# A change to a kernel

A Trainium2 kernel in raw Bass. Each change is traced through the code before it is run; then its result is given, and at the end why.

## The inputs

From the reference program:

~~~python
D_MODEL = 1024
BATCH = 1
SEQ = 1024
DEPTH = 2
GRID_W = 64
CTX_LEN = 256
EPS = 1e-6
NEG_INF = -1e30
HEAD_DIM = 64
N_Q_HEADS = (D_MODEL // 2) // HEAD_DIM
N_KV_HEADS = N_Q_HEADS // 4
Q_GROUP = N_Q_HEADS // N_KV_HEADS
WINDOW = 128
BLOCK = 128
ROPE_BASE = 10000.0
ATT_WIDTH = N_Q_HEADS * HEAD_DIM
KV_WIDTH = N_KV_HEADS * HEAD_DIM
GM_WIDTH = D_MODEL // 2
GM_GROUPS = 8
GM_GROUP_DIM = GM_WIDTH // GM_GROUPS
CHUNK = 128
Q_END = ATT_WIDTH
KV_END = Q_END + 2 * KV_WIDTH
IN_WIDTH = KV_END + 2 * GM_WIDTH
MIX_WIDTH = ATT_WIDTH + GM_WIDTH
POOL_SIZES = (2, 4, 8, 16)
POOL_GROUPS = len(POOL_SIZES)
POOL_GROUP_DIM = D_MODEL // POOL_GROUPS
D_FF_DENSE = 256 * ((8 * D_MODEL // 3 + 255) // 256)
N_EXPERTS = 8
TOP_K = 2
D_FF_EXPERT = 7 * D_MODEL // 2
N_EVEN = (DEPTH + 1) // 2
N_ODD = DEPTH // 2
kernel_name = "hybrid_window_gmlp_pool_moe_dit"
_drawn_inputs = setup_inputs
def setup_inputs(seed: int = 0) -> dict:
    key = jax.random.key(seed)
    ks = jax.random.split(key, 24)
    D = D_MODEL
    f32 = jnp.float32
    nrm = lambda k, shp, s: jax.random.normal(k, shp, f32) * s
    return {
        "x": nrm(ks[0], (BATCH, SEQ, D), 1.0),
        "c": nrm(ks[1], (BATCH, D), 1.0),
        "ctx": nrm(ks[2], (BATCH, CTX_LEN, D), 1.0),
        "c_ctx": nrm(ks[3], (D,), 1.0),
        "w_ada": nrm(ks[4], (DEPTH, D, 6 * D), D ** -0.5),
        "b_ada": nrm(ks[5], (DEPTH, 6 * D), 0.02),
        "w_in": nrm(ks[6], (N_EVEN, D, IN_WIDTH), D ** -0.5),
        "attn_sink": nrm(ks[7], (N_EVEN, N_Q_HEADS), 1.0),
        "gm_gain": 1.0 + nrm(ks[8], (N_EVEN, GM_WIDTH), 0.1),
        "gm_w_s": nrm(ks[9], (N_EVEN, GM_GROUPS, CHUNK, CHUNK), CHUNK ** -0.5),
        "gm_b_s": 1.0 + nrm(ks[10], (N_EVEN, GM_GROUPS, CHUNK), 0.1),
        "w_out": nrm(ks[11], (N_EVEN, MIX_WIDTH, D), MIX_WIDTH ** -0.5),
        "ffn_w_gate": nrm(ks[12], (N_EVEN, D, D_FF_DENSE), D ** -0.5),
        "ffn_w_up": nrm(ks[13], (N_EVEN, D, D_FF_DENSE), D ** -0.5),
        "ffn_w_down": nrm(ks[14], (N_EVEN, D_FF_DENSE, D), D_FF_DENSE ** -0.5),
        "pool_w": nrm(ks[15], (N_ODD, POOL_GROUPS, POOL_GROUP_DIM, POOL_GROUP_DIM), POOL_GROUP_DIM ** -0.5),
        "pool_scale": 1.0 + nrm(ks[16], (N_ODD, D), 0.1),
        "router_w": nrm(ks[17], (N_ODD, D, N_EXPERTS), D ** -0.5),
        "moe_w_gate": nrm(ks[18], (N_ODD, N_EXPERTS, D, D_FF_EXPERT), D ** -0.5),
        "moe_w_up": nrm(ks[19], (N_ODD, N_EXPERTS, D, D_FF_EXPERT), D ** -0.5),
        "moe_w_down": nrm(ks[20], (N_ODD, N_EXPERTS, D_FF_EXPERT, D), D_FF_EXPERT ** -0.5),
        "final_gain": 1.0 + nrm(ks[21], (D,), 0.1),
    }
def setup_inputs(seed=0):
    import zlib
    import numpy as np
    out = dict(_drawn_inputs(seed))
    spreads = {}
    factors = {'attn_sink': 31.127}
    for name, (base, spread) in spreads.items():
        noise = np.random.default_rng([zlib.crc32(name.encode()), seed]).standard_normal(out[name].shape)
        drawn = base * np.exp(spread * noise) if base else spread * noise
        out[name] = __import__('jax').numpy.asarray(drawn.astype(out[name].dtype))
    for name, factor in factors.items():
        out[name] = (out[name] * factor).astype(out[name].dtype)
    return out
~~~

## The kernel

This version passes the check below. Parts that the changes do not touch are left out, as marked.

~~~python
from contextlib import ExitStack
import numpy as np
import concourse.bass as bass
from concourse import mybir
P = 128
D = 1024
SEQ = 1024
CTX_LEN = 256
DEPTH = 2
GRID_W = 64
EPS = 1e-6
NEG_INF = -1e30
HEAD = 64
Q_HEADS = D // 2 // HEAD
KV_WIDTH = Q_HEADS // 4 * HEAD
Q_END = Q_HEADS * HEAD
KV_END = Q_END + 2 * KV_WIDTH
# ... lines 18 to 29 left out
KD = D // P
# ... lines 31 to 33 left out
FB = CHUNK_FF // P
TOKENS = 512
TILES_PASS = TOKENS // P
EARLY_TILES = 3
# ... lines 38 to 44 stand in the diff
LISTED_TILES = SLOT_TILES + TILES_PASS
def constants():
    f = np.float32
    out = {"ident": np.eye(P, dtype=f), "ones": np.ones((P, P), f)}
# ... lines 49 to 80 left out
    def sem(name):
        used.append(nc.alloc_semaphore(f"{phase}_{name}"))
        return used[-1]
    ctx.callback(clear)
    return sem
def modulation_phase(nc, mod, dram, keep, first_load):
    F, R = mybir.dt.float32, mybir.dt.float32r
    ACT, ALU = mybir.ActivationFunctionType, mybir.AluOpType
    ctx = ExitStack()
    with ctx:
        def sb(n, s, d=F):
            return ctx.enter_context(nc.sbuf_tensor(f"mod_{n}", s, d))
        def ps(n, s):
            bank = ctx.enter_context(nc.psum_tensor(f"mod_{n}_ps", [P, 512], F))
# ... lines 95 to 97 left out
        sem = phase_semaphores(nc, ctx, "mod")
# ... lines 99 to 144 left out
        def _(pe):
# ... lines 146 to 155 left out
            def columns(n):
# ... lines 157 to 256 left out
def projection_phase(nc, w_in, w_ada, dram, keep):
    F, R = mybir.dt.float32, mybir.dt.float32r
    ACT, ALU = mybir.ActivationFunctionType, mybir.AluOpType
    ctx = ExitStack()
    with ctx:
        def sb(n, s, d=F):
            return ctx.enter_context(nc.sbuf_tensor(f"proj_{n}", s, d))
        def ps(n, s):
            bank = ctx.enter_context(nc.psum_tensor(f"proj_{n}_ps", [P, 512], F))
# ... lines 266 to 268 left out
        sem = phase_semaphores(nc, ctx, "proj")
        W = 256
# ... lines 271 to 306 left out
        def _(sp):
            rows = w_in.rearrange("a (k p) f -> p (a k) f", p=P)
            for i, piece in enumerate(PIECES):
# ... lines 310 to 312 left out
                at = {"q0": 0, "q1": W, "kv": Q_END, "u0": KV_END, "u1": KV_END + W, "v0": KV_END + 2 * W,
# ... lines 314 to 322 left out
        def _(pe):
# ... lines 324 to 344 left out
            for u, (i, t) in enumerate(UNITS):
# ... lines 346 to 350 left out
                for k in range(KD):
                    wh, wl = w_hi[i % 2][:, k, :], w_lo[i % 2][:, k, :]
# ... lines 353 to 408 left out
        def _(dve):
# ... lines 410 to 418 left out
            def rotate(u, t, heads):
# ... lines 420 to 424 left out
                halves = "p (h a s f) -> p h a s f"
# ... lines 426 to 499 left out
def attention_phase(nc, sink, w_ada, b_ada, gm, dram, keep):
    F, R = mybir.dt.float32, mybir.dt.float32r
    ACT, ALU, AX = mybir.ActivationFunctionType, mybir.AluOpType, mybir.AxisListType
    ctx = ExitStack()
    with ctx:
# ... lines 505 to 508 left out
        sem = phase_semaphores(nc, ctx, "att")
# ... lines 510 to 547 left out
        def _(sp):
# ... lines 549 to 557 left out
            def load_gating():
                sp.dma_start(w_s[:, :, :], gm["w_s"].rearrange("a g t s -> t (a g) s")).then_inc(w_s_ld, 16)
                sp.dma_start(gain[:, :], gm["gain"][0, :].partition_broadcast(P)).then_inc(gain_ld, 16)
                at = 0
# ... lines 562 to 577 left out
        def _(pe):
            def score(s):
                n, h = STEPS[s]
                first, last, at = band(n)
# ... lines 582 to 606 left out
            def value(g, quarter):
# ... lines 608 to 610 left out
                cols = slice(side * HEAD, (side + 1) * HEAD)
# ... lines 612 to 617 left out
                for odd, m in parts[quarter * len(parts) // 4:(quarter + 1) * len(parts) // 4]:
                    at, tile = tiles[m]
# ... lines 620 to 764 left out
def mixer_output_phase(nc, gm, ffn_w, dram, keep):
    F, R = mybir.dt.float32, mybir.dt.float32r
    ACT, ALU = mybir.ActivationFunctionType, mybir.AluOpType
    ctx = ExitStack()
    with ctx:
        def sb(n, s, d=F):
            return ctx.enter_context(nc.sbuf_tensor(f"mix_{n}", s, d))
        def ps(n, s):
            bank = ctx.enter_context(nc.psum_tensor(f"mix_{n}_ps", [P, 512], F))
# ... lines 774 to 776 left out
        sem = phase_semaphores(nc, ctx, "mix")
# ... lines 778 to 782 left out
        first = ctx.enter_context(nc.sbuf_tensor("mix_first", [VEC_ROWS, 2, P], F, side="right"))
# ... lines 784 to 799 left out
        y_ps = [ps(f"y{i}", [P, 512]) for i in range(4)]
# ... lines 801 to 818 left out
        def _(sp):
# ... lines 820 to 825 left out
            for t in range(TX):
# ... lines 827 to 830 left out
                if t == 1:
# ... lines 832 to 834 left out
                    halves = dram["pool_mod"].rearrange("v (h d) -> (v h) d", h=2)
# ... lines 836 to 849 left out
        def _(pe):
# ... lines 851 to 882 left out
            def first_tile(b):
                pe.wait_ge(w_split, b + 1)
                pe.wait_ge(cat_split, 1 + b * KB // 4)
                for k in range(b * KB, (b + 1) * KB):
                    for half in range(2):
                        bank, cols = y_ps[half], slice(half * 512, (half + 1) * 512)
# ... lines 889 to 893 left out
            def project(t):
# ... lines 895 to 899 left out
                for half in range(2):
# ... lines 901 to 904 left out
                    cols = slice(half * 512, (half + 1) * 512)
# ... lines 906 to 973 left out
        def _(dve):
# ... lines 975 to 979 left out
            def gate(g):
                cols = slice(g * HEAD, (g + 1) * HEAD)
# ... lines 982 to 991 left out
            def columns():
                dve.wait_ge(col_mm, 1)
                for i, (layer, vector) in enumerate(REST_VECTORS):
                    if vector >= 3:
                        cols = keep["ffn_cols"] if layer == 0 else keep["moe_cols"]
# ... lines 997 to 1000 left out
            def add(t):
                dve.wait_ge(y_mm, t + 1)
                if t:
                    dve.wait_ge(x_ok, t)
                for half in range(2):
                    x = dve.tensor_tensor(gated[:, half * 512:(half + 1) * 512], y_ps[2 * (t % 2) + half][:, :],
                                          keep["gate0"][:, half * 512:(half + 1) * 512], ALU.mult)
                x.then_inc(y_read, 1)
                dve.wait_ge(y_read, t + 1)
                dve.wait_ge(x_ld[t % 2], 16 * (t // 2 + 1))
                dve.tensor_tensor(x_new[t % 2][:, :], gated[:, :], x_new[t % 2][:, :], ALU.add).then_inc(x_ok, 1)
# ... lines 1012 to 1043 left out
def pool_phase(nc, pool_scale, router_w, ident, dram, keep):
    F, R = mybir.dt.float32, mybir.dt.float32r
    ACT, ALU = mybir.ActivationFunctionType, mybir.AluOpType
    ctx = ExitStack()
    with ctx:
        def sb(n, s, d=F):
            return ctx.enter_context(nc.sbuf_tensor(f"pool_{n}", s, d))
        def ps(n, s):
            bank = ctx.enter_context(nc.psum_tensor(f"pool_{n}_ps", [P, 512], F))
# ... lines 1053 to 1055 left out
        sem = phase_semaphores(nc, ctx, "pool")
# ... lines 1057 to 1059 left out
        GD = D // G
# ... lines 1061 to 1074 left out
        E = N_EXPERTS
# ... lines 1076 to 1080 left out
        y_ps = [ps(f"y{i}", [P, 512]) for i in range(4)]
# ... lines 1082 to 1095 left out
        h_rounded, h_split, tables_ok, band_ok = sem("h_rounded"), sem("h_split"), sem("tables_ok"), sem("band_ok")
# ... lines 1097 to 1118 left out
        def _(pe):
            def difference(t):
# ... lines 1121 to 1127 left out
                for g in range(G):
                    cols = slice(g * GD, (g + 1) * GD)
                    at = g * GD % 512
# ... lines 1131 to 1148 left out
            def project(t):
# ... lines 1150 to 1152 left out
                for g in range(G):
                    bank = y_ps[2 * (t % 2) + g * GD // 512]
                    at = g * GD % 512
# ... lines 1156 to 1265 left out
        def _(dve):
# ... lines 1267 to 1304 left out
            for t in range(TX):
# ... lines 1306 to 1321 left out
                for half in range(2):
                    cols = slice(half * 512, (half + 1) * 512)
# ... lines 1324 to 1360 left out
def routing_phase(nc, dram, keep):
    F, I = mybir.dt.float32, mybir.dt.int32
    ACT, ALU, AX = mybir.ActivationFunctionType, mybir.AluOpType, mybir.AxisListType
    ctx = ExitStack()
    with ctx:
        def sb(n, s, d=F):
            return ctx.enter_context(nc.sbuf_tensor(f"route_{n}", s, d))
        def ps(n, s):
            bank = ctx.enter_context(nc.psum_tensor(f"route_{n}_ps", [P, 512], F))
# ... lines 1370 to 1372 left out
        sem = phase_semaphores(nc, ctx, "route")
        E = N_EXPERTS
        before = sb("before", [P, P])
# ... lines 1376 to 1400 left out
        half_of, halves = sb("half_of", [P, TOKENS // ROUND]), sb("halves", [P, E, TOKENS // ROUND])
# ... lines 1402 to 1550 left out
            dve.tensor_copy(keep["table"][:, :, :], table_f[0:1, :, :])
# ... lines 1552 to 1556 left out
    F, I = mybir.dt.float32, mybir.dt.int32
# ... lines 1558 to 1562 left out
        sem = phase_semaphores(nc, ctx, "out")
# ... lines 1564 to 1608 left out
def expert_mlp_phase(nc, name, shape, weights, columns, ident, rows_of, y_rows, table, aside=None, gate_row=None, results=None, y_out=None, x_rows=None, early=None, pooled=None, x2=None, pool_mod=None):
    F, R = mybir.dt.float32, mybir.dt.float32r
    ACT, ALU, AX = mybir.ActivationFunctionType, mybir.AluOpType, mybir.AxisListType
    passes, C = shape
    gate_w, up_w, down_w = weights
    ctx = ExitStack()
    with ctx:
# ... lines 1616 to 1622 left out
        sem = phase_semaphores(nc, ctx, name)
# ... lines 1624 to 1627 left out
        d_hi = [sb(f"d_hi{i}", [P, FB, D], R) for i in range(2)]
        d_lo, raw_d = zip(*(in_place(f"d_lo{i}", [P, FB, D]) for i in range(2)))
# ... lines 1630 to 1638 left out
        h_full = sb("h_full", [P, FB, TOKENS])
        x_full = h_full
        h = [sb(f"h{i}", [P, FB, 2, TOKENS], R) for i in range(2)]
        y_t = sb("y_t", [P, KD, TOKENS])
# ... lines 1643 to 1646 left out
        y_ps = [ps(f"y{i}") for i in range(4)]
# ... lines 1648 to 1653 left out
                sem(n) for n in ("pool_x_ld", "pool_mod_ld", "pool_sq", "pool_root", "pool_ready", "pool_scaled", "pool_h"))
            pool_h_in, pool_square, pool_shift, pool_scale = x_rows, y_out[:, 1, :], y_out[:, 2, :], y_out[:, 3, :]
        y_stored = [sem(f"y_st{t}") for t in range(TILES_PASS)]
        g_rounded, u_rounded, d_rounded = (sem(n) for n in ("g_rnd", "u_rnd", "d_rnd"))
# ... lines 1658 to 1670 stand in the diff
            if table is not None or p:
                eng.wait_ge(y_stored[t], p * 16 + S0)
        weighed = sem("weighed") if table is not None else None
        scattered = sem("scattered") if table is not None else None
        def weight_at(t):
            return 1.0 if table is None else results.weight_now[:, t:t + 1]
        W0, U0, X0, H0, Y0, A0, T0, O0 = 1, 2 * FB, KD, FB, 2 * KD, 4, KD, TILES_PASS
        block = ctx.enter_context(nc.Block())
        def each_pass(eng, body):
            if table is None:
                for p in range(passes):
                    body(p)
                return
            with eng.Fori(0, passes) as p:
                width_no = eng.value_load(table[0:1, 1, bass.ds(p, 1)], min_val=0, max_val=len(WIDTHS))
                with eng.If(width_no > 0):
                    body(p)
                    eng.nop()
        def each_width(eng, who, body):
# ... lines 1690 to 1699 left out
            def tree(first, last):
# ... lines 1701 to 1708 left out
                if last - first == 1:
                    with nc.body(f"{node(first, last)}_else", valid_engines=this):
# ... lines 1711 to 1713 left out
            def load_width(p):
                nc.regs_mov(chosen, eng.value_load(table[0:1, 1, bass.ds(p, 1)], min_val=0, max_val=len(WIDTHS)))
            nc.regs_mov(counter, 0)
            load_width(0)
            nc.br(head, engines=this)
            with nc.body(head, valid_engines=this):
                p = nc.snap(counter, min_val=0, max_val=passes)
                width_no = nc.snap(chosen, min_val=0, max_val=len(WIDTHS))
                eng.br_cond(width_no <= 0, on_true=f"{end}_far", on_false=node(1, len(WIDTHS)))
                tree(1, len(WIDTHS))
                with nc.body(tail, valid_engines=this):
                    nc.regs_add(counter, counter, 1)
                    nc.br(head, engines=this)
                with nc.body(f"{end}_far", valid_engines=this):
# ... lines 1728 to 1734 stand in the diff
                            eng.br(tail).branch_hint(leaving)
            nc.switch_bb(end)
        def has_next(p):
            return table is not None or p + 1 < passes
        def parity(p, c):
            return (c if table is not None else p * C + c) % 2
        def chunk_pairs(eng, p, first, last, body):
            pairs = (last - first + 1) // 2
            with eng.Fori(0, pairs) as i:
                body(2 * i + first, parity(p, first))
                body(2 * i + first + 1, parity(p, first + 1))
            for c in range(first + 2 * pairs, last + 1):
                body(c, parity(p, c))
        @block.sync
        def _(sp):
            def pick(w, expert, lo_row, rows, lo_col, cols):
                if table is None:
                    return w[0, bass.ds(lo_row, rows), bass.ds(lo_col, cols)]
                return w[bass.ds(expert, 1), bass.ds(lo_row, rows), bass.ds(lo_col, cols)].rearrange("a r c -> (a r) c")
# ... lines 1754 to 1760 left out
            def load_down(p, c, par, expert):
                sp.wait_ge(y_done, (p * C + c - 1) * KD + Y0)
# ... lines 1763 to 1768 left out
            def one_pass(p):
                expert = expert_of(p)
                def step(c, par):
                    load_in(p, c, par, expert)
                    load_down(p, c - 1, 1 - par, expert)
# ... lines 1774 to 1779 left out
            else:
                sp.wait_ge(early["ffn_first_ld"], 32)
                sp.sem_inc(g_loaded[0], 16)
                sp.sem_inc(u_loaded[0], 16)
            each_pass(sp, one_pass)
        @block.gpsimd
        def _(pool):
            pool.sem_inc(x_turned, X0)
# ... lines 1788 to 1791 left out
            def add_result(p):
                for t in range(TILES_PASS):
                    pool.wait_ge(y_left, p * TILES_PASS + t + 1 + O0)
                    pool.wait_ge(y_right, p * TILES_PASS + t + 1 + O0)
# ... lines 1796 to 1805 left out
            def scatter_result(p):
                pool.wait_ge(u_done, (p + 1) * C * FB + 1 + U0)
                for t in range(TILES_PASS):
# ... lines 1809 to 1811 left out
                    pool.wait_ge(y_right, p * TILES_PASS + t + 1 + O0)
                    pool.sem_inc(scattered, 1)
# ... lines 1814 to 1819 left out
            def last_pass(p):
# ... lines 1821 to 1825 left out
                for t in range(TILES_PASS):
                    pool.wait_ge(y_left, p * TILES_PASS + t + 1 + O0)
                    pool.wait_ge(y_right, p * TILES_PASS + t + 1 + O0)
# ... lines 1829 to 1862 left out
        def _(pe):
            pe.sem_inc(u_done, U0)
            pe.sem_inc(y_done, Y0)
            def turn_rows(p, k):
                if k == 0:
                    if table is not None or p:
                        pe.wait_ge(x_loaded, (p + FETCHED) * TILES_PASS * 16)
                    pe.wait_ge(silu_done, p * C * FB + H0)
                    pe.wait_ge(h_whole, p * C * FB + H0)
                if k >= 4:
                    pe.wait_ge(x_whole, p * KD + k - 3)
                for t in range(TILES_PASS):
                    last = pe.transpose(x_ps[k % 4][:, t * P:(t + 1) * P], x_rows[:, t, k * P:(k + 1) * P],
                                        ident[:, :])
                last.then_inc(x_turned, 1)
            def product(bank, wh, wl, moving, width, narrow, start, stop):
# ... lines 1879 to 1885 stand in the diff
            def hidden(p, c, par, width, narrow):
                n = p * C + c
                if type(c) is int and c == 0:
                    pe.wait_ge(x_split, (p + 1) * KD + 2)
                for f in range(FB):
                    for bank, w_hi, w_lo, split, freed, done in (
                            (g_ps[f], g_hi[par], g_lo[par], g_split, silu_done, g_done),
                            (u_ps[f], u_hi[par], u_lo[par], u_split, h_whole, u_done)):
                        if f == 0:
                            pe.wait_ge(split, n + W0 + 1)
                        pe.wait_ge(freed, n * FB + f - FB + 1 + H0)
                        for k in range(KD):
# ... lines 1898 to 1904 stand in the diff
                if ready_next:
                    for k in range(4):
                        turn_rows(p + 1, k)
                pe.wait_ge(d_split, n + W0 + 1)
                pe.wait_ge(h_split, (n + 1) * FB + H0)
                for db in range(KD):
                    if ready_next and db < KD - 4:
                        turn_rows(p + 1, db + 4)
# ... lines 1913 to 1931 stand in the diff
                                                ident[:, :])
                        final = t == tiles - 1 and half == 1
                        last.then_inc(y_turned, KD - (2 * tiles - 1) if final else 1)
            def hidden_few(p, c, par):
                n = p * C + c
                early = type(c) is int and c < 2
                if early and c == 0:
                    pe.wait_ge(x_split, (p + 1) * KD + 2)
                if not early:
                    pe.wait_ge(h_whole, (n - 1) * FB + H0)
                for side, split in enumerate((g_split, u_split)):
                    pe.wait_ge(split, n + W0 + 1)
                    bank = g_ps[par][:, side * CHUNK_FF:(side + 1) * CHUNK_FF]
                    for k in range(KD):
                        wh, wl = (w[par][:, k, side, :] for w in (gu_hi, gu_lo))
                        pe.matmul(bank, x[:, k, 0, 0:P], wh, start=(k == 0), stop=False)
                        pe.matmul(bank, x[:, k, 0, 0:P], wl, start=False, stop=False)
                        last = pe.matmul(bank, x[:, k, 1, 0:P], wh, start=False, stop=(k == KD - 1))
                last.then_inc(u_done, FB)
            def turn_few(p, c, par):
                n = p * C + c
                pe.wait_ge(h_whole, (n + 1) * FB + H0)
                if not (type(c) is int and c == 0):
                    pe.wait_ge(h_split, (n - 1) * FB + H0)
# ... lines 1956 to 1958 left out
            def down_few(p, c, par):
                n = p * C + c
                first, final = (type(c) is int and c == at for at in (0, C - 1))
                if first:
                    pe.wait_ge(y_left, p * TILES_PASS + O0)
                    pe.wait_ge(y_right, p * TILES_PASS + O0)
                pe.wait_ge(d_split, n + W0 + 1)
                pe.wait_ge(h_split, (n + 1) * FB + H0)
# ... lines 1967 to 1969 left out
                for half in range(2):
                    cols = slice(half * 512, (half + 1) * 512)
                    for f in range(FB):
                        if final:
                            turn_rows(p + 1, 4 + half * FB + f)
                        hh, hl = (h[par][:, f, i, 0:P] for i in range(2))
# ... lines 1976 to 1978 left out
                last.then_inc(y_done, KD)
            def pass_of_few(p, load_width):
                def step(c, par):
                    hidden_few(p, c, par)
                    down_few(p, c - 1, 1 - par)
                    turn_few(p, c, par)
                hidden_few(p, 0, parity(p, 0))
                turn_few(p, 0, parity(p, 0))
                step(1, parity(p, 1))
                chunk_pairs(pe, p, 2, C - 1, step)
                leaving = pe.mark_branch_hint_location()
                load_width(p + 1)
                down_few(p, C - 1, parity(p, C - 1))
                pe.sem_inc(y_turned, KD)
                return leaving
            def one_pass(p, width, narrow, load_width):
                if few(width):
                    return pass_of_few(p, load_width)
# ... lines 1997 to 2008 stand in the diff
                    turn_rows(0, k)
            else:
                pe.sem_inc(x_turned, KD)
            each_width(pe, "pe", one_pass)
        @block.scalar
        def _(act):
            act.sem_inc(silu_done, H0)
            act.sem_inc(y_left, O0)
# ... lines 2017 to 2029 left out
            def silu(p, c, f, width, narrow):
                n = p * C + c
                if narrow:
                    act.wait_ge(halves_added, 2 * (n * FB + f) + 1)
                    gate = h_full[:, f, 0:width]
                else:
                    act.wait_ge(g_done, n * FB + f + 1)
                    act.wait_ge(h_split, n * FB + f - FB + 1 + H0)
                    gate = g_ps[f][:, 0:width]
                act.activation(h_full[:, f, 0:width], gate, ACT.Silu).then_inc(silu_done, 1)
            def round_hidden(p, c, par, f, width):
                n = p * C + c
                act.wait_ge(h_whole, n * FB + f + 1 + H0)
                act.wait_ge(y_done, (n - 1) * KD + Y0)
                act.activation(h[par][:, f, 0, 0:width], h_full[:, f, 0:width], ACT.Copy).then_inc(h_rounded, 1)
            def ready_tokens(p):
                act.wait_ge(u_done, p * C * FB + U0)
                act.wait_ge(h_split, p * C * FB + H0)
                for k in range(KD):
                    act.wait_ge(x_turned, p * KD + k + 1 + X0)
                    act.wait_ge(x_split, p * KD + k - 1 + 2)
                    act.activation(x_full[:, k % 2, :], x_ps[k % 4][:, :], ACT.Identity,
                                   scale=columns[:, 0, k:k + 1], bias=columns[:, 1, k:k + 1]).then_inc(x_whole, 1)
# ... lines 2053 to 2057 left out
            def round_few(p, c, par):
                n = p * C + c
                act.wait_ge(g_done, (n + 1) * FB)
                act.wait_ge(y_done, (n - 1) * KD + Y0)
                act.activation(h[par][:, :, 0, 0:P], u_ps[par][:, 0:CHUNK_FF].rearrange("p (f q) -> p f q", f=FB), ACT.Copy)\
                   .then_inc(h_rounded, FB)
            def pass_of_few(p, load_width):
                act.wait_ge(y_turned, p * KD + T0)
                act.dma_start(gate_all, gate_row.partition_broadcast(P)).then_inc(gate_loaded, 16)
                def step(c, par, round_next=True):
                    silu_few(p, c, par)
                    round_d(p, c, par)
                    round_few(p, c, par)
                    if round_next:
                        round_g(p, c + 2, par)
                        round_u(p, c + 2, par)
# ... lines 2074 to 2081 left out
            def one_pass(p, width, narrow, load_width):
# ... lines 2083 to 2086 left out
                def step(c, par, round_next=True):
                    if round_next:
                        round_g(p, c + 1, 1 - par)
                    silu(p, c, 0, width, narrow)
                    if round_next:
                        round_u(p, c + 1, 1 - par)
                    round_hidden(p, c, par, 0, width)
                    silu(p, c, 1, width, narrow)
                    round_hidden(p, c, par, 1, width)
                    round_d(p, c, par)
# ... lines 2097 to 2119 left out
                leaving = act.mark_branch_hint_location() if table is not None else None
# ... lines 2121 to 2126 left out
                for t in range(TILES_PASS):
                    if t < tiles:
                        act.wait_ge(y_turned, p * KD + 2 * t + 1 + T0)
# ... lines 2130 to 2132 left out
                        act.activation(y_out[:, t, 0:D // 2], y_ps[2 * t % 4][:, :], ACT.Copy, scale=weight_at(t))\
                           .then_inc(y_left, TILES_PASS - tiles + 1 if t == tiles - 1 else 1)
                return leaving
            if table is None:
                act.sem_inc(x_whole, KD)
                act.sem_inc(x_rounded, KD)
# ... lines 2139 to 2146 left out
            act.sem_inc(all_stored, 1)
        @block.vector
        def _(dve):
            if table is not None:
                dve.memset(y_t[:, :, :], 0.0).then_inc(y_added, A0)
                dve.wait_ge(y_added, A0)
            else:
                dve.sem_inc(y_added, A0)
            dve.sem_inc(g_split, W0)
            dve.sem_inc(u_split, W0)
            dve.sem_inc(d_split, W0)
            dve.sem_inc(h_whole, H0)
            dve.sem_inc(h_split, H0)
            dve.sem_inc(x_split, 2)
            dve.sem_inc(y_right, O0)
            dve.sem_inc(y_turned, T0)
# ... lines 2163 to 2171 left out
            def add_halves(to, bank, width):
                dve.reduce_sum(to, bank[:, 0:2 * width].rearrange("p (s w) -> p w s", s=2), AX.X).then_inc(halves_added, 1)
            def add_gate(p, c, f, width):
                n = p * C + c
                dve.wait_ge(g_done, n * FB + f + 1)
                dve.wait_ge(h_split, n * FB + f - FB + 1 + H0)
                add_halves(h_full[:, f, 0:width], g_ps[f], width)
            def add_up(p, c, f, width):
                dve.wait_ge(u_done, (p * C + c) * FB + f + 1 + U0)
                add_halves(h_full[:, f, TOKENS // 2:TOKENS // 2 + width], u_ps[f], width)
            def whole(p, c, f, width, narrow):
                n = p * C + c
                up = u_ps[f][:, 0:width]
                if narrow:
                    up = h_full[:, f, TOKENS // 2:TOKENS // 2 + width]
                    dve.wait_ge(halves_added, 2 * (n * FB + f) + 2)
                dve.wait_ge(silu_done, n * FB + f + 1 + H0)
                dve.wait_ge(u_done, n * FB + f + 1 + U0)
                dve.tensor_tensor(h_full[:, f, 0:width], h_full[:, f, 0:width], up, ALU.mult)\
                   .then_inc(h_whole, 1)
            def rest_hidden(p, c, par, f, width):
                n = p * C + c
# ... lines 2194 to 2199 stand in the diff
                gate = columns[:, 2, db:db + 1]
                if first:
                    dve.tensor_scalar(y_t[:, db, 0:cols], y_ps[db % 4][:, 0:cols], gate, None, ALU.mult)\
                       .then_inc(y_added, 1)
                else:
                    dve.wait_ge(y_added, (n - 1) * KD + db + 1 + A0)
                    dve.scalar_tensor_tensor(y_t[:, db, 0:cols], y_ps[db % 4][:, 0:cols], gate,
                                             y_t[:, db, 0:cols], ALU.mult, ALU.add).then_inc(y_added, 1)
# ... lines 2208 to 2211 left out
            def whole_few(p, c, par):
                n = p * C + c
                dve.wait_ge(silu_done, (n + 1) * FB + H0)
                gated = h_full[:, par, 0:CHUNK_FF]
                dve.tensor_tensor(gated, gated, g_ps[par][:, CHUNK_FF:2 * CHUNK_FF], ALU.mult).then_inc(h_whole, FB)
            def rest_few(p, c, par):
                dve.wait_ge(h_rounded, (p * C + c + 1) * FB)
                dve.tensor_tensor(h[par][:, :, 1, 0:P], u_ps[par][:, 0:CHUNK_FF].rearrange("p (f q) -> p f q", f=FB),
                                  h[par][:, :, 0, 0:P].bitcast(F), ALU.subtract).then_inc(h_split, FB)
            def pass_of_few(p, load_width):
                dve.sem_inc(halves_added, 2 * C * FB)
                def step(c, par, rest_next=True):
                    whole_few(p, c, par)
                    rest_u(p, c + 1, 1 - par)
                    rest_d(p, c, par)
                    rest_few(p, c, par)
                    if rest_next:
                        rest_g(p, c + 2, par)
                rest_g(p, 1, parity(p, 1))
                chunk_pairs(dve, p, 0, C - 2, step)
                step(C - 1, parity(p, C - 1), False)
                for k in range(KD):
                    split_tokens(p + 1, k)
                load_width(p + 1)
                dve.wait_ge(y_done, (p + 1) * C * KD + Y0)
                dve.wait_ge(gate_loaded, (p + 1) * 16)
                dve.wait_ge(y_stored[0], p * 16 + S0)
                for half in range(2):
                    cols = slice(half * 512, (half + 1) * 512)
                    dve.wait_ge(weighed, p + 1)
                    last = dve.scalar_tensor_tensor(y_out[:, 0, cols], y_ps[half][:, :], weight_at(0), gate_all[:, cols],
# ... lines 2243 to 2256 stand in the diff
                        rest_g(p, c + 1, 1 - par)
                    if narrow:
                        add_up(p, c, 0, width)
                    whole(p, c, 0, width, narrow)
                    if narrow:
                        add_gate(p, c, 1, width)
                        rest_hidden(p, c, par, 0, width)
                    if rest_next:
                        rest_u(p, c + 1, 1 - par)
                    if narrow:
                        add_up(p, c, 1, width)
                    else:
                        rest_hidden(p, c, par, 0, width)
                    whole(p, c, 1, width, narrow)
                    if share == 1:
                        dve.wait_ge(y_turned, p * KD + T0)
                        if early is not None and p == 0:
                            for stored in early["x_st"]:
# ... lines 2275 to 2291 stand in the diff
                       .then_inc(pool_scaled, 1)
                    dve.wait_ge(pool_scaled, t + 1)
                    dve.tensor_tensor(row, row, pool_shift, ALU.add).then_inc(pool_h, 1)
                if has_next(p):
                    chunk_pairs(dve, p, 2, C - 2, step)
                else:
                    chunk_pairs(dve, p, 2, C - 4, step)
# ... lines 2299 to 2301 left out
                    dve.reciprocal(pooled["early_rstd"][:, :], pooled["early_root"][:, :]).then_inc(pool_ready, 1)
                    dve.wait_ge(pool_ready, 3)
                    modulate_pooled(0)
                    modulate_pooled(1)
# ... lines 2306 to 2324 stand in the diff
                    dve.wait_ge(y_turned, p * KD + 2 * t + 2 + T0)
                    wait_stored(dve, p, t)
                    if table is not None:
                        dve.wait_ge(weighed, p + 1)
                    dve.tensor_scalar(y_out[:, t, D // 2:D], y_ps[(2 * t + 1) % 4][:, :], weight_at(t), None, ALU.mult)\
                       .then_inc(y_right, TILES_PASS - tiles + 1 if t == tiles - 1 else 1)
                return leaving
# ... lines 2332 to 2337 left out
            else:
                dve.sem_inc(x_split, KD)
# ... lines 2340 to 2342 left out
def backbone(nc, a, tables, out):
    F, R, I = mybir.dt.float32, mybir.dt.float32r, mybir.dt.int32
    dram = dict(tables)
    for name, shape, dtype in (("pool_mod", [4, D], F), ("x2", [SEQ, D], F), ("x3", [SEQ + TOKENS, D], F),
                               ("xn", [SEQ + TOKENS, D], F)):
        dram[name] = nc.dram_tensor(f"scratch_{name}", shape, dtype).ap()
    outer = ExitStack()
    with outer:
# ... lines 2351 to 2364 left out
            "table": sb(outer, "table", [1, 2, MAX_PASSES_PAD], I),
# ... lines 2366 to 2372 left out
        with left:
            keep["attn_cols"] = left.enter_context(nc.sbuf_tensor("attn_cols", [P, 4, KD], F))
            keep["c_silu"] = left.enter_context(nc.sbuf_tensor("c_silu", [P, 2, KD], F))
            with right:
# ... lines 2377 to 2409 left out
                with nc.sbuf_tensor("mod_sum", [P, len(REST_VECTORS) - PROJ_VECTORS, D], F) as keep["mod_sum"]:
                    keep["w_out_raw_at"] = nc.sbuf_base
                    keep["w_out_raw"] = nc.alloc_sbuf_tensor_at("w_out_raw", [P, KD, D], F, offset=nc.sbuf_base)
                    at = keep["gm_bias_at"] = nc.sbuf_base + 2 * KD * D * 4
# ... lines 2414 to 2524 left out
            def add(pool, t, rows):
                return pool.indirect_dma_start(dram["x3"][0:SEQ, :], bass.IndirectOffsetOnAxis(ap=keep["row_now"][:, t:t + 1], axis=0),
                                               rows, None, bounds_check=SEQ - 1, oob_is_err=False, compute_op=mybir.AluOpType.add)
# ... lines 2528 to 2553 left out
    for name, table in constants().items():
# ... lines 2555 to 2559 left out
~~~

## The check

Each version is built for the chip and then run in the instruction-level simulator with its race detector on. The run must end, and the outputs must be finite and agree with the reference within bounds. A version can fail by a data race, a semaphore race, a deadlock, NaN or inf, wrong values, a read of memory that it has not written, or a refusal by the build. The simulator fills memory that was never written with NaN and refuses most reads of bytes that still belong to an earlier tile. The race detector takes semaphore waits and drains, with what follows from them, as order. Queue order serves between TensorE's matmuls and transposes, except in the row-tile case below; on another engine it does not order a compute instruction's write after an earlier compute instruction's read, whatever the distance. It also counts as data races, when nothing orders them, two engines on one PSUM bank and 32-partition quadrant, reads included; two matmuls from different row tiles of one tiling mode into one bank and quadrant; and two Pool instructions in which different Q7 cores both read or both write the same 16 partitions, the cores being counted from each operand's start partition. A wait on an engine's compute instruction covers its earlier compute instructions. Most reads of SBUF or PSUM bytes last written under another tensor's name are refused, padding included.

## Change 1, to the kernel above

~~~diff
--- before.py
+++ after.py
@@ -38,7 +38,7 @@
 ROUND = 16
 W_OUT_ROWS = 2
 W_OUT_BLOCKS = KD // W_OUT_ROWS
-WIDTHS = (128, 144, 160) + tuple(range(256, TOKENS + 1, ROUND))
+WIDTHS = tuple(range(P, TOKENS + 1, ROUND))
 MAX_PASSES = N_EXPERTS + (TOP_K * SEQ - N_EXPERTS) // TOKENS
 MAX_PASSES_PAD = 16
 SLOT_TILES = MAX_PASSES * TILES_PASS
@@ -1658,13 +1658,16 @@
         g_split, u_split, d_split = (sem(n) for n in ("g_spl", "u_spl", "d_spl"))
         x_turned, x_rounded, x_whole, x_split = (sem(n) for n in ("x_t", "x_rnd", "x_wh", "x_spl"))
         g_done, u_done, silu_done, h_whole, h_rounded, h_split = (sem(n) for n in ("g_mm", "u_mm", "silu", "h_wh", "h_rnd", "h_spl"))
-        halves_added, y_whole = sem("halves"), sem("y_wh")
+        halves_added = sem("halves")
         y_done, y_added, y_turned, y_left, y_right = (sem(n) for n in ("y_mm", "y_add", "y_t2", "y_l", "y_r"))
         X_STORED = 16 * (TX - TILES_PASS + TILES_PASS // 2) if early is not None else 0
         gate_loaded = sem("gate_ld") if table is not None else None
         gate_all = y_t[:, 0:2, :].rearrange("p a b -> p (a b)")
         def few(width):
             return table is not None and width == P
+        def packed(db, width):
+            at = db % 2 * (TOKENS // 2)
+            return y_ps[db // 2][:, at:at + width]
         S0 = 0 if table is None else 16
         FETCHED = 0 if table is None else 1
         def wait_stored(eng, p, t):
@@ -1728,7 +1731,7 @@
                     eng.br(end)
                 for k, width in enumerate(WIDTHS):
                     with nc.body(node(k + 1, k + 1), valid_engines=this):
-                        leaving = body(p, width, 2 * width < TOKENS - 2 * ROUND, load_width)
+                        leaving = body(p, width, 2 * width <= TOKENS, load_width)
                         if leaving is None:
                             eng.br(tail)
                         else:
@@ -1879,7 +1882,7 @@
                 if narrow:
                     out = bank[:, 0:2 * width].rearrange("p (s w) -> p s w", s=2)
                     pe.matmul(out, wh, moving[:, :, 0:width], start=start, stop=False)
-                    return pe.matmul(out, wl, moving[:, :, 0:width], start=False, stop=stop)
+                    return pe.matmul(bank[:, 0:width], wl, moving[:, 0, 0:width], start=False, stop=stop)
                 pe.matmul(bank[:, 0:width], wh, moving[:, 0, 0:width], start=start, stop=False)
                 pe.matmul(bank[:, 0:width], wh, moving[:, 1, 0:width], start=False, stop=False)
                 return pe.matmul(bank[:, 0:width], wl, moving[:, 0, 0:width], start=False, stop=stop)
@@ -1898,7 +1901,7 @@
                             wh, wl = (w[:, k, f * P:(f + 1) * P] for w in (w_hi, w_lo))
                             last = product(bank, wh, wl, x[:, k, :, :], width, narrow, k == 0, k == KD - 1)
                         last.then_inc(done, 1)
-            def down(p, c, par, width, narrow, ready_next=False):
+            def down(p, c, par, width, ready_next=False):
                 n = p * C + c
                 pe.wait_ge(y_left, p * TILES_PASS + O0)
                 pe.wait_ge(y_right, p * TILES_PASS + O0)
@@ -1913,19 +1916,39 @@
                     pe.wait_ge(y_added, n * KD + db - 3 + A0)
                     for f in range(FB):
                         wh, wl = (w[:, f, db * P:(db + 1) * P] for w in (d_hi[par], d_lo[par]))
-                        last = product(y_ps[db % 4], wh, wl, h[par][:, f, :, :], width, narrow, f == 0, f == FB - 1)
+                        last = product(y_ps[db % 4], wh, wl, h[par][:, f, :, :], width, False, f == 0, f == FB - 1)
                     last.then_inc(y_done, 1)
-            def turn_result(p, width, narrow):
+            def down_packed(p, c, par, width, ready_next=False):
+                n = p * C + c
+                first, final = (type(c) is int and c == at for at in (0, C - 1))
+                if first:
+                    pe.wait_ge(y_left, p * TILES_PASS + O0)
+                    pe.wait_ge(y_right, p * TILES_PASS + O0)
+                if ready_next:
+                    for k in range(4):
+                        turn_rows(p + 1, k)
+                pe.wait_ge(d_split, n + W0 + 1)
+                pe.wait_ge(h_split, (n + 1) * FB + H0)
+                for db in range(KD):
+                    if ready_next and db < KD - 4:
+                        turn_rows(p + 1, db + 4)
+                    out = packed(db, width)
+                    for f in range(FB):
+                        wh, wl = (w[:, f, db * P:(db + 1) * P] for w in (d_hi[par], d_lo[par]))
+                        hh, hl = (h[par][:, f, i, 0:width] for i in range(2))
+                        pe.matmul(out, wh, hh, start=first and f == 0 and db % 2 == 0, stop=False, skip_group_check=True)
+                        pe.matmul(out, wh, hl, start=False, stop=False, skip_group_check=True)
+                        last = pe.matmul(out, wl, hh, start=False, stop=final and f == FB - 1, skip_group_check=True)
+                    last.then_inc(y_done, 1)
+            def turn_result(p, width):
                 tiles = -(-width // P)
-                if narrow:
-                    pe.wait_ge(y_whole, p + 1)
                 for t in range(tiles):
                     if t >= 2:
                         pe.wait_ge(y_left, p * TILES_PASS + t - 1 + O0)
                         pe.wait_ge(y_right, p * TILES_PASS + t - 1 + O0)
                     for half in range(2):
                         bank = y_ps[(2 * t + half) % 4]
-                        if t == 0 and not narrow:
+                        if t == 0:
                             pe.wait_ge(y_added, ((p + 1) * C - 1) * KD + (KD if half else 5) + A0)
                         for j in range(4):
                             last = pe.transpose(bank[:, j * P:(j + 1) * P], y_t[:, 4 * half + j, t * P:(t + 1) * P],
@@ -1997,12 +2020,20 @@
                 hidden(p, 0, parity(p, 0), width, narrow)
                 def step(c, par):
                     hidden(p, c, par, width, narrow)
-                    down(p, c - 1, 1 - par, width, narrow)
-                chunk_pairs(pe, p, 1, C - 1, step)
+                    if narrow:
+                        down_packed(p, c - 1, 1 - par, width)
+                    else:
+                        down(p, c - 1, 1 - par, width)
+                if narrow:
+                    step(1, parity(p, 1))
+                chunk_pairs(pe, p, 2 if narrow else 1, C - 1, step)
                 leaving = pe.mark_branch_hint_location() if table is not None else None
-                down(p, C - 1, parity(p, C - 1), width, narrow, has_next(p))
+                if narrow:
+                    down_packed(p, C - 1, parity(p, C - 1), width, has_next(p))
+                else:
+                    down(p, C - 1, parity(p, C - 1), width, has_next(p))
                 load_width(p + 1)
-                turn_result(p, width, narrow)
+                turn_result(p, width)
                 return leaving
             if early is None:
                 for k in range(KD):
@@ -2194,6 +2225,10 @@
                 dve.wait_ge(h_rounded, n * FB + f + 1)
                 dve.tensor_tensor(h[par][:, f, 1, 0:width], h_full[:, f, 0:width], h[par][:, f, 0, 0:width].bitcast(F),
                                   ALU.subtract).then_inc(h_split, 1)
+            def take_packed(p, db, width):
+                dve.wait_ge(y_done, ((p + 1) * C - 1) * KD + (db | 1) + 1 + Y0)
+                dve.tensor_scalar(y_t[:, db, 0:width], packed(db, width), columns[:, 2, db:db + 1], None, ALU.mult)\
+                   .then_inc(y_added, 1)
             def add(p, c, db, cols, first=False):
                 n = p * C + c
                 dve.wait_ge(y_done, n * KD + db + 1 + Y0)
@@ -2243,14 +2278,14 @@
                                                     ALU.mult, ALU.mult)
                 last.then_inc(y_right, TILES_PASS)
                 dve.sem_inc(y_added, C * KD)
-                dve.sem_inc(y_whole, 1)
             def one_pass(p, width, narrow, load_width):
                 if few(width):
                     return pass_of_few(p, load_width)
-                cols = 2 * width if narrow else width
-                if not narrow and table is not None:
+                if narrow:
+                    dve.sem_inc(y_added, (C - 1) * KD)
+                elif table is not None:
                     dve.sem_inc(halves_added, 2 * C * FB)
-                def step(c, par, share=2, rest_next=True):
+                def step(c, par, share=0 if narrow else 2, rest_next=True):
                     if narrow:
                         add_gate(p, c, 0, width)
                     if rest_next:
@@ -2275,17 +2310,17 @@
                                 dve.wait_ge(stored, X_STORED)
                     if share:
                         for db in range(2):
-                            add(p, c - 1, db, cols, share == 1)
+                            add(p, c - 1, db, width, share == 1)
                     rest_hidden(p, c, par, 1, width)
                     if share:
                         for db in range(2, 5):
-                            add(p, c - 1, db, cols, share == 1)
+                            add(p, c - 1, db, width, share == 1)
                     rest_d(p, c, par)
                     if share:
                         for db in range(5, KD):
-                            add(p, c - 1, db, cols, share == 1)
+                            add(p, c - 1, db, width, share == 1)
                 step(0, parity(p, 0), 0)
-                step(1, parity(p, 1), 1)
+                step(1, parity(p, 1), 0 if narrow else 1)
                 def modulate_pooled(t):
                     row = pool_h_in[:, t, :]
                     dve.scalar_tensor_tensor(row, row, pooled["early_rstd"][:, t:t + 1], pool_scale, ALU.mult, ALU.mult)\
@@ -2306,19 +2341,17 @@
                     chunk_pairs(dve, p, C - 3, C - 2, step)
                     modulate_pooled(2)
                     modulate_pooled(3)
-                step(C - 1, parity(p, C - 1), 2, has_next(p))
+                step(C - 1, parity(p, C - 1), 0 if narrow else 2, has_next(p))
                 leaving = dve.mark_branch_hint_location() if table is not None else None
+                if narrow:
+                    dve.wait_ge(y_turned, p * KD + T0)
                 for db in range(KD):
                     if has_next(p):
                         split_tokens(p + 1, db)
-                    add(p, C - 1, db, cols)
-                if narrow:
-                    dve.wait_ge(y_added, (p + 1) * C * KD + A0)
-                    dve.tensor_tensor(y_t[:, :, 0:width], y_t[:, :, 0:width], y_t[:, :, width:cols], ALU.add)\
-                       .then_inc(y_whole, 1)
-                else:
-                    dve.wait_ge(y_added, (p + 1) * C * KD + A0)
-                    dve.sem_inc(y_whole, 1)
+                    if narrow:
+                        take_packed(p, db, width)
+                    else:
+                        add(p, C - 1, db, width)
                 load_width(p + 1)
                 tiles = -(-width // P)
                 for t in range(tiles):
~~~

### Trace

1. The diff, hunk by hunk:
- `WIDTHS` becomes 128, 144, ..., 512: 25 entries, where there were 20.
- `y_whole` goes. `packed(db, width)` names bank `db // 2` of `y_ps`, columns from 0 or 256.
- `narrow` becomes `2 * width <= TOKENS`.
- In narrow `product`, the `wl` matmul covers only the high part, into `bank[:, 0:width]`.
- `down` loses `narrow`. `down_packed` is new and accumulates all chunks in the four `y_ps` banks. `turn_result` waits on `y_added` at every width.
- PE `one_pass` takes chunk 1 out of the loop when narrow and calls the packed form.
- DVE gets `take_packed`, an early `sem_inc(y_added, (C - 1) * KD)`, share 0 when narrow, a moved `y_turned` wait, and no halves sum over `y_t`.

2. Sizes. D_FF_EXPERT is 3584. The steps call f = 0 and 1, so FB = 2, CHUNK_FF = 256 and C = 14. KD = 8. Width 128 with a table goes to `pass_of_few`, so narrow means 144 to 256. The largest hidden output is 2 * 256 = 512 fp32, exactly one bank. In `h_full` the gate uses 0:256 and up uses 256:512, so they do not overlap. At width 256 `packed` gives 0:256 and 256:512, also without overlap.

3. Do any uses of the old signatures or of `y_whole` remain? Its printed uses were the allocation, the wait in `turn_result` and three increments, and all are removed. All calls of `down` and `turn_result` match the new parameters. The dense phase takes the branch without a table; its call to the body is left out. The routing lines that turn counts into an index of `WIDTHS` are left out too. The printed users take `len(WIDTHS)` or enumerate it.

4. Hidden values when narrow. At k = 0 the first matmul starts over `bank[:, 0:2 * width]`, writing wh*xh and wh*xl. The second adds wl*xh to 0:width. `add_halves` sums both parts, giving the same three terms as the wide form; only the tiny wl*xl term is lost. The stop flag now falls on a matmul that names only half of the columns. On the chip, the Trainium skill's PSUM page says `last_mm` has no observable effect. How the group check treats a stop on part of the group is not shown; this call does not pass `skip_group_check`. The point stays a risk, not a finding.

5. Does packed accumulation clear the wrong bits? Chunk 0, db 0: `start` is true at f = 0 and clears bank 0's bits, then writes 0:w. db 1 has no start: columns 256:256+w have clear bits, so its first matmul overwrites, and later ones add. db 2 starts bank 1, and so on to bank 3. For chunk 5 no start occurs, so all matmuls add. The clear of each bank precedes the odd block in PE order, so no partial sum is lost.

6. Is `first` recognised? `type(c) is int and c == 0` needs a Python 0. `step(1, parity(p, 1))` stands outside the loop, so `down_packed(p, 0, ...)` gets int 0. `chunk_pairs(pe, p, 2, C - 1, step)` makes 6 pairs, c = 2 to 13, with parities 0 and 1; its down calls cover 1 to 12. The call with int 13 is last and sets stop. DVE's loop runs 2 to 12 (five pairs and a leftover), then 13. Each side handles 14 chunks.

7. Who frees `y_ps` before chunk 0? The wait for `y_left` and `y_right` at `p * TILES_PASS + O0` covers evacuation of the previous transposes. Later chunks have no reader between them.

8. Reads at the end. `take_packed` waits for `(db | 1) + 1` past `((p + 1) * C - 1) * KD + Y0`. db 0 waits for block 1, db 2 for block 3, db 6 for block 7. Each bank is thus complete before DVE reads it, while PE writes only later banks. No bank conflict arises here.

9. `turn_result` reuses bank 0 after `y_added` reaches base + 5: takes 0 to 4 have finished, so bank 0 is read and `y_t` blocks 0 to 3 are written. Half 1 and bank 1 wait for all 8. Tile 1 uses banks 2 and 3, read by then. Narrow has two tiles at most. At width 144, columns 144:256 of `y_t` are old values, but the memset to 0.0 initialised them under this name.

10. Can the early `y_added` increment satisfy a wrong wait? Before pass p the total is A0 + 112p. Adding 104 gives the base `((p + 1) * 14 - 1) * 8 + A0`; eight takes complete 112. PE's wait needs 5 or 8 beyond that base, so the increment alone never satisfies it. For the previous pass, DVE waited for `y_turned` at `2 * t + 2`, which follows PE's last `y_added` wait. A few pass adds 112 at its end and its printed PE code has no such wait. Values stay ordered.

11. Is `y_t` overwritten while PE still reads it? The removed share-1 path held the `y_turned` wait; when narrow, `dve.wait_ge(y_turned, p * KD + T0)` now precedes the takes. After a few pass `gate_all` aliases blocks 0 and 1: its last DVE read increments `y_right`, PE's chunk 0 waits for it, and `y_done` leads back to the take. The write after read is therefore ordered by semaphores.

12. Waits lost with the per-chunk adds: DVE no longer waits for `y_done` within chunks. Writing h low for chunk n needs down n - 2 finished. ACT's `round_hidden` waits for `y_done` at `(n - 1) * KD + Y0`, and `rest_hidden` waits for `h_rounded`. `load_down` has its own `y_done` wait. The split helpers' bodies are partly left out.

13. Could the longer `db | 1` wait close a cycle? Take 2 needs product 3, preceded by `turn_rows` 7, which needs `x_whole` 4. ACT's item 3 needs two splits; DVE has issued splits 0, 1 and 2 before take 2. Take 0 needs product 1 and `turn_rows` 5, so `x_whole` 2, whose item 1 needs no split. Takes 4 and 6 depend on products without turns. PE, ACT and DVE all advance.

14. Operands: `take_packed` has one PSUM input, a [P, 1] SBUF scalar and an SBUF output, legal on VectorE. Gate scaling once at the end equals scaling per chunk. `halves_added` still totals 2 * C * FB per pass.

15. Weighing: no certain fault appears. The riskiest new access is DVE's read of packed banks during PE's last blocks, closed by `(db | 1) + 1 + Y0`. Remaining doubt lies in the half-width stop in `product` and in unseen width lookup. The forecast is a pass.

Verdict before the run: it passes the check (chance of passing: 76 in 100).

### Result

The version passed the check. It also gave the right result on a Trainium2 chip.

## Why change 1 passed

A near version failed with a data race:

~~~text
PsumBankConflict: PSUM bank conflict (core 0): DVE READ(moe_y0) and the earlier PE WRITE(moe_y0) both use PSUM bank 4, partitions 0-31, and nothing orders them: the earlier instruction is PE instruction #9085 and engine DVE is only synchronized with PE instructions through #9075.
Prior Instruction I-16016 :  PE Matmult out=[dt.float32@moe_y0_set+256:[[512, 128], [1, 240]]] in=[dt.float32r@moe_h1_set+1024:[[2048, 128], [1, 240]], dt.float32r@moe_d_lo1_set+1152:[[2048, 128], [1, 128]]] start_tensor_calc=False stop_tensor_calc=True tile_size=(128, 128) tile_position=(0, 0)  update:S[moe_y_mm]++1
[cut]
~~~

From that version to this one:

~~~diff
--- before.py
+++ after.py
@@ -2227,5 +2227,5 @@
                                   ALU.subtract).then_inc(h_split, 1)
             def take_packed(p, db, width):
-                dve.wait_ge(y_done, ((p + 1) * C - 1) * KD + db + 1 + Y0)
+                dve.wait_ge(y_done, ((p + 1) * C - 1) * KD + (db | 1) + 1 + Y0)
                 dve.tensor_scalar(y_t[:, db, 0:width], packed(db, width), columns[:, 2, db:db + 1], None, ALU.mult)\
                    .then_inc(y_added, 1)
~~~

The riskiest place is the last chunk, where VectorE reads a packed bank that TensorE may still be filling. `packed(db, width)` puts two blocks in bank `db // 2`: db 0 at column 0 and db 1 at column 256 of `y_ps[0]`. The deciding rule stands both in the checker's description and in the Trainium skill's PSUM page: two engines may not touch the same bank and quadrant unordered, even at disjoint columns.

`take_packed` waits for `((p + 1) * C - 1) * KD + (db | 1) + 1 + Y0`. For db 0 that is 2 blocks of the last chunk, for db 2 it is 4, for db 6 it is 8. Both halves of the bank are finished, and no later block of the pass returns to it. `turn_result` then waits on `y_added` before transposing into it.

The near version waited for `db + 1`, so db 0 started after block 0. The message names the odd block: `moe_y0_set+256`, width 240, `stop_tensor_calc=True`. DVE was synchronized through #9075 and the writer was #9085. The ten instructions fit block 1's work: four transposes from `turn_rows(p + 1, 5)` and six matmuls. Odd blocks already had the right count; `db | 1` changes only even ones. The passing version also ran correctly on the chip.

The trace in hindsight. The forecast was right. Step 8 decided it, computing the waits for db 0, 2 and 6; the near run confirms that this line is needed. Step 9 closes the later reuse by transposes. The result settles step 4's doubt, the `stop` on half of the group, as far as this run goes, and step 3's unseen width lookup for the counts this input gave. Steps 12 and 13 lean partly on left-out split helpers, and step 2's C = 14 on a shape that is not printed.

To carry over. When two accumulation blocks are packed into one PSUM bank and quadrant, check that a reader on another engine waits for the last write to the whole bank, not just for its own columns, unless the later write itself waits for the read.
